# RMS-norm statistics on ScalarE: the activation function of the shared `root` helper

A Trainium2 kernel in raw Bass, reviewed for correctness before it was run.

## The reference

~~~python
import math
import jax, jax.numpy as jnp
from jax import lax
import numpy as np
D_MODEL = 1024
BATCH = 1
SEQ = 256
DEPTH = 2
DEC_BATCH = 8
DEC_SEQ = 4
PAST_LEN = 2048
PAGE_SIZE = 128
MIX_A = D_MODEL // 2
SSM_GROUP = 16
NG_A = MIX_A // SSM_GROUP
SSM_STATE = 64
MIX_B = D_MODEL - MIX_A
HD_B = 64
NH_B = MIX_B // HD_B
CHUNK = 128
MIX_WIDTH = MIX_A + MIX_B
IN_WIDTH = MIX_A + 2 * MIX_B
D_FF = ((8 * D_MODEL // 3 + 63) // 64) * 64
N_EXPERTS = 8
TOP_K = 2
D_FF_EXPERT = D_FF // 2
N_DENSE = (DEPTH + 1) // 2
N_MOE = DEPTH // 2
EPS = 1e-6
DT_MIN = 1e-3
DT_MAX = 1e-1
kernel_name = "hybrid_s5_gmlp_decoder_step"
def rmsnorm(x, g):
    xf = x.astype(jnp.float32)
    y = xf * lax.rsqrt(jnp.mean(xf * xf, axis=-1, keepdims=True) + EPS)
    return (y * g.astype(jnp.float32)).astype(x.dtype)
def layernorm(x, g, b):
    xf = x.astype(jnp.float32)
    mu = jnp.mean(xf, axis=-1, keepdims=True)
    xc = xf - mu
    var = jnp.mean(xc * xc, axis=-1, keepdims=True)
    y = xc * lax.rsqrt(var + EPS) * g.astype(jnp.float32) + b.astype(jnp.float32)
    return y.astype(x.dtype)
def _cmul(ar, ai, br, bi):
    return ar * br - ai * bi, ar * bi + ai * br
def _scan_combine(e1, e2):
    a1r, a1i, b1r, b1i = e1
    a2r, a2i, b2r, b2i = e2
    ar, ai = _cmul(a2r, a2i, a1r, a1i)
    br, bi = _cmul(a2r, a2i, b1r, b1i)
    return ar, ai, br + b2r, bi + b2i
def s5_mixer(u, h0_re, h0_im, a_re, a_im, log_dt, b_re, b_im, c_re, c_im, d_skip, w_glu, b_glu):
    bsz, L = u.shape[0], u.shape[1]
    uf = u.astype(jnp.float32)
    dt = jnp.exp(log_dt.astype(jnp.float32))[:, None]
    lam_re = a_re.astype(jnp.float32)
    lam_im = a_im.astype(jnp.float32)
    mag = jnp.exp(lam_re * dt)
    ab_re = mag * jnp.cos(lam_im * dt)
    ab_im = mag * jnp.sin(lam_im * dt)
    den = lam_re * lam_re + lam_im * lam_im
    nr = ab_re - 1.0
    q_re = (nr * lam_re + ab_im * lam_im) / den
    q_im = (ab_im * lam_re - nr * lam_im) / den
    bb_re, bb_im = _cmul(q_re[..., None], q_im[..., None],
                         b_re.astype(jnp.float32), b_im.astype(jnp.float32))
    bu_re = jnp.einsum('blgh,gph->blgp', uf, bb_re)
    bu_im = jnp.einsum('blgh,gph->blgp', uf, bb_im)
    i_re, i_im = _cmul(ab_re, ab_im, h0_re.astype(jnp.float32), h0_im.astype(jnp.float32))
    bu_re = bu_re.at[:, 0].add(i_re)
    bu_im = bu_im.at[:, 0].add(i_im)
    lam_b_re = jnp.broadcast_to(ab_re, bu_re.shape)
    lam_b_im = jnp.broadcast_to(ab_im, bu_im.shape)
    _, _, h_re, h_im = lax.associative_scan(_scan_combine, (lam_b_re, lam_b_im, bu_re, bu_im), axis=1)
    y = (jnp.einsum('blgp,ghp->blgh', h_re, c_re.astype(jnp.float32))
         - jnp.einsum('blgp,ghp->blgh', h_im, c_im.astype(jnp.float32))
         + d_skip.astype(jnp.float32) * uf)
    y = jax.nn.gelu(y)
    z = jnp.einsum('blgh,ghk->blgk', y, w_glu.astype(jnp.float32)) + b_glu.astype(jnp.float32)
    out = z[..., :SSM_GROUP] * jax.nn.sigmoid(z[..., SSM_GROUP:])
    return out.reshape(bsz, L, MIX_A).astype(u.dtype), h_re[:, -1], h_im[:, -1]
def sgu_mixer(u, v, w_s, b_s, ln_g, ln_b):
    bsz, L = u.shape[0], u.shape[1]
    u = jax.nn.gelu(u)
    v = layernorm(jax.nn.gelu(v), ln_g, ln_b)
    c = min(L, CHUNK)
    n = L // c
    mask = jnp.tril(jnp.ones((c, c), dtype=bool))
    ws = jnp.where(mask[None], w_s[:, :c, :c], 0.0)
    vc = v.reshape(bsz, n, c, NH_B, HD_B)
    s = jnp.einsum('hqk,bnkhd->bnqhd', ws, vc) + b_s[:, :c].T[None, None, :, :, None]
    out = u * s.reshape(bsz, L, NH_B, HD_B)
    return out.reshape(bsz, L, MIX_B), v
def swiglu(x, wg, wu, wd):
    return (jax.nn.silu(x @ wg) * (x @ wu)) @ wd
def moe_swiglu(x, w_router, b_router, we_gate, we_up, we_down):
    logits = (x @ w_router).astype(jnp.float32) + b_router.astype(jnp.float32)
    top_v, top_i = lax.top_k(logits, TOP_K)
    top_w = jax.nn.softmax(top_v, axis=-1)
    gates = jnp.sum(jax.nn.one_hot(top_i, N_EXPERTS, dtype=jnp.float32) * top_w[..., None], axis=-2)
    out = jnp.zeros(x.shape, jnp.float32)
    for e in range(N_EXPERTS):
        out = out + gates[..., e:e + 1] * swiglu(x, we_gate[e], we_up[e], we_down[e]).astype(jnp.float32)
    return out.astype(x.dtype)
def _trunk(x, h0_re, h0_im, norm_mix, w_in, ssm_a_re, ssm_a_im, ssm_log_dt, ssm_b_re, ssm_b_im,
           ssm_c_re, ssm_c_im, ssm_d, glu_w, glu_b, sgu_w, sgu_b, sgu_ln_g, sgu_ln_b,
           out_norm_a, out_norm_b, w_out, norm_ffn, ffn_w_gate, ffn_w_up, ffn_w_down,
           router_w, router_b, moe_w_gate, moe_w_up, moe_w_down, norm_final):
    bsz, L = x.shape[0], x.shape[1]
    new_re, new_im, new_v = [], [], []
    for layer in range(DEPTH):
        hn = rmsnorm(x, norm_mix[layer])
        z = hn @ w_in[layer]
        ua = z[..., :MIX_A].reshape(bsz, L, NG_A, SSM_GROUP)
        ub = z[..., MIX_A:MIX_A + MIX_B].reshape(bsz, L, NH_B, HD_B)
        vb = z[..., MIX_A + MIX_B:].reshape(bsz, L, NH_B, HD_B)
        ya, hr, hi = s5_mixer(ua, h0_re[layer], h0_im[layer], ssm_a_re[layer], ssm_a_im[layer],
                              ssm_log_dt[layer], ssm_b_re[layer], ssm_b_im[layer],
                              ssm_c_re[layer], ssm_c_im[layer], ssm_d[layer],
                              glu_w[layer], glu_b[layer])
        yb, vn = sgu_mixer(ub, vb, sgu_w[layer], sgu_b[layer], sgu_ln_g[layer], sgu_ln_b[layer])
        ycat = jnp.concatenate([rmsnorm(ya, out_norm_a[layer]), rmsnorm(yb, out_norm_b[layer])], axis=-1)
        x = x + ycat @ w_out[layer]
        hn2 = rmsnorm(x, norm_ffn[layer])
        if layer % 2 == 0:
            j = layer // 2
            f = swiglu(hn2, ffn_w_gate[j], ffn_w_up[j], ffn_w_down[j])
        else:
            j = layer // 2
            f = moe_swiglu(hn2, router_w[j], router_b[j], moe_w_gate[j], moe_w_up[j], moe_w_down[j])
        x = x + f
        new_re.append(hr)
        new_im.append(hi)
        new_v.append(vn)
    y = rmsnorm(x, norm_final)
    return y, jnp.stack(new_re), jnp.stack(new_im), jnp.stack(new_v)
def setup_inputs(seed: int = 0) -> dict:
    key = jax.random.key(seed)
    ks = jax.random.split(key, 40)
    f32 = jnp.float32
    nrm = lambda k, shape, s: (jax.random.normal(k, shape, f32) * s)
    n_idx = jnp.arange(SSM_STATE, dtype=f32)
    inp = {}
    inp['x_prompt'] = nrm(ks[0], (BATCH, SEQ, D_MODEL), 1.0)
    inp['x_sample'] = nrm(ks[1], (DEC_BATCH, DEC_SEQ, D_MODEL), 1.0)
    inp['state_ssm_re'] = nrm(ks[2], (DEPTH, DEC_BATCH, NG_A, SSM_STATE), 0.5)
    inp['state_ssm_im'] = nrm(ks[3], (DEPTH, DEC_BATCH, NG_A, SSM_STATE), 0.5)
    inp['norm_mix'] = 1.0 + nrm(ks[4], (DEPTH, D_MODEL), 0.02)
    inp['w_in'] = nrm(ks[5], (DEPTH, D_MODEL, IN_WIDTH), D_MODEL ** -0.5)
    inp['ssm_a_re'] = -0.5 + nrm(ks[6], (DEPTH, NG_A, SSM_STATE), 0.01)
    inp['ssm_a_im'] = math.pi * n_idx + nrm(ks[7], (DEPTH, NG_A, SSM_STATE), 0.01)
    inp['ssm_log_dt'] = jax.random.uniform(ks[8], (DEPTH, NG_A), f32, math.log(DT_MIN), math.log(DT_MAX))
    inp['ssm_b_re'] = nrm(ks[9], (DEPTH, NG_A, SSM_STATE, SSM_GROUP), (2 * SSM_GROUP) ** -0.5)
    inp['ssm_b_im'] = nrm(ks[10], (DEPTH, NG_A, SSM_STATE, SSM_GROUP), (2 * SSM_GROUP) ** -0.5)
    inp['ssm_c_re'] = nrm(ks[11], (DEPTH, NG_A, SSM_GROUP, SSM_STATE), (2 * SSM_STATE) ** -0.5)
    inp['ssm_c_im'] = nrm(ks[12], (DEPTH, NG_A, SSM_GROUP, SSM_STATE), (2 * SSM_STATE) ** -0.5)
    inp['ssm_d'] = nrm(ks[13], (DEPTH, NG_A, SSM_GROUP), 1.0)
    inp['glu_w'] = nrm(ks[14], (DEPTH, NG_A, SSM_GROUP, 2 * SSM_GROUP), SSM_GROUP ** -0.5)
    inp['glu_b'] = nrm(ks[15], (DEPTH, NG_A, 2 * SSM_GROUP), 0.02)
    inp['sgu_w'] = nrm(ks[16], (DEPTH, NH_B, CHUNK, CHUNK), CHUNK ** -0.5)
    inp['sgu_b'] = 1.0 + nrm(ks[17], (DEPTH, NH_B, CHUNK), 0.02)
    inp['sgu_ln_g'] = 1.0 + nrm(ks[18], (DEPTH, NH_B, HD_B), 0.02)
    inp['sgu_ln_b'] = nrm(ks[19], (DEPTH, NH_B, HD_B), 0.02)
    inp['out_norm_a'] = 1.0 + nrm(ks[20], (DEPTH, MIX_A), 0.02)
    inp['out_norm_b'] = 1.0 + nrm(ks[21], (DEPTH, MIX_B), 0.02)
    inp['w_out'] = nrm(ks[22], (DEPTH, MIX_WIDTH, D_MODEL), MIX_WIDTH ** -0.5)
    inp['norm_ffn'] = 1.0 + nrm(ks[23], (DEPTH, D_MODEL), 0.02)
    inp['ffn_w_gate'] = nrm(ks[24], (N_DENSE, D_MODEL, D_FF), D_MODEL ** -0.5)
    inp['ffn_w_up'] = nrm(ks[25], (N_DENSE, D_MODEL, D_FF), D_MODEL ** -0.5)
    inp['ffn_w_down'] = nrm(ks[26], (N_DENSE, D_FF, D_MODEL), D_FF ** -0.5)
    inp['router_w'] = nrm(ks[27], (N_MOE, D_MODEL, N_EXPERTS), D_MODEL ** -0.5)
    inp['router_b'] = nrm(ks[28], (N_MOE, N_EXPERTS), 0.01)
    inp['moe_w_gate'] = nrm(ks[29], (N_MOE, N_EXPERTS, D_MODEL, D_FF_EXPERT), D_MODEL ** -0.5)
    inp['moe_w_up'] = nrm(ks[30], (N_MOE, N_EXPERTS, D_MODEL, D_FF_EXPERT), D_MODEL ** -0.5)
    inp['moe_w_down'] = nrm(ks[31], (N_MOE, N_EXPERTS, D_FF_EXPERT, D_MODEL), D_FF_EXPERT ** -0.5)
    inp['norm_final'] = 1.0 + nrm(ks[32], (D_MODEL,), 0.02)
    return inp
def reference(x_prompt, x_sample, state_ssm_re, state_ssm_im, norm_mix, w_in, ssm_a_re, ssm_a_im,
              ssm_log_dt, ssm_b_re, ssm_b_im, ssm_c_re, ssm_c_im, ssm_d, glu_w, glu_b, sgu_w, sgu_b,
              sgu_ln_g, sgu_ln_b, out_norm_a, out_norm_b, w_out, norm_ffn, ffn_w_gate, ffn_w_up,
              ffn_w_down, router_w, router_b, moe_w_gate, moe_w_up, moe_w_down, norm_final):
    weights = (norm_mix, w_in, ssm_a_re, ssm_a_im, ssm_log_dt, ssm_b_re, ssm_b_im, ssm_c_re, ssm_c_im,
               ssm_d, glu_w, glu_b, sgu_w, sgu_b, sgu_ln_g, sgu_ln_b, out_norm_a, out_norm_b, w_out,
               norm_ffn, ffn_w_gate, ffn_w_up, ffn_w_down, router_w, router_b, moe_w_gate, moe_w_up,
               moe_w_down, norm_final)
    h0 = jnp.zeros((DEPTH, x_prompt.shape[0], NG_A, SSM_STATE), jnp.float32)
    y_prompt, ssm_re_prompt, ssm_im_prompt, _ = _trunk(x_prompt, h0, h0, *weights)
    y_sample, ssm_re_sample, ssm_im_sample, sgu_v_sample = _trunk(x_sample, state_ssm_re, state_ssm_im, *weights)
    return (y_prompt, y_sample, ssm_re_prompt, ssm_im_prompt, ssm_re_sample, ssm_im_sample, sgu_v_sample)
_drawn_inputs = setup_inputs
def setup_inputs(seed=0):
    import zlib
    import numpy as np
    out = dict(_drawn_inputs(seed))
    spreads = {}
    factors = {'ssm_a_re': 63.54,
     'sgu_ln_g': 8.311,
     'sgu_ln_b': 8.06,
     'router_b': 4.583,
     'norm_final': 20.478,
     'sgu_b': 2.677}
    for name, (base, spread) in spreads.items():
        noise = np.random.default_rng([zlib.crc32(name.encode()), seed]).standard_normal(out[name].shape)
        drawn = base * np.exp(spread * noise) if base else spread * noise
        out[name] = __import__('jax').numpy.asarray(drawn.astype(out[name].dtype))
    for name, factor in factors.items():
        out[name] = (out[name] * factor).astype(out[name].dtype)
    return out
~~~

## The kernel before

This version passed the check below.

Parts that the change does not touch are left out, as marked.

~~~python
from contextlib import ExitStack
import numpy as np
import concourse.bass as bass
from concourse import mybir
F32 = mybir.dt.float32
F32R = mybir.dt.float32r
I32 = mybir.dt.int32
U32 = mybir.dt.uint32
ALU = mybir.AluOpType
ACT = mybir.ActivationFunctionType
AX = mybir.AxisListType
P = 128
DEPTH = 2
DM = 1024
KT = DM // P
BS, LS = 8, 4
NSAMP = BS * LS
NPROMPT = 256
T = NSAMP + NPROMPT
CH = 4
NCS = NSAMP // CH
NCP = NPROMPT // CH
NCH = NCS + NCP
TILES = [(0, NSAMP), (NSAMP, P), (NSAMP + P, P)]
MIX = DM // 2
MT = MIX // P
IN_W = 3 * MIX
NG, GH, NST = 32, 16, 64
NP = NG // 2
NH, HD = 8, 64
QC = 128
FF = 1376
FT = 11
NE = 8
EPS = 1e-6
PIECES = 4
FCH = [(0, 512), (512, 1024), (1024, FF)]
MAXPASS = 3
TAB = MAXPASS * NE + 1
TWO_PI = 6.283185307179586
C1 = 6.28125
C2 = TWO_PI - C1
ROUND = 12582912.0
PI_SAFE = 3.1415925
COLS = {}
# ... lines 46 to 51 left out
NCOL = _at
X_OUT = [0, 24]
X_DENSE = [8, 16]
X_MOE = 32
NRAW, NSPLIT = 6, 9
HALF_CHUNKS = 33
DENSE = 2 * HALF_CHUNKS
SHIFT = 6
assert (DENSE + SHIFT) % NSPLIT == 0 and DENSE % NRAW == 0
POOL_SLOTS = (3, 7)
MPAIRS = 5
NSLOT = 9
SLOT = 2 * FF
LEAD = KT
PER = 2 * KT + FT
STEPS = ([("up", k) for k in range(KT)] + [("gate", 0), ("gate", 1), ("gate", 2)]
         + [("down", k) for k in range(FT)] + [("gate", k) for k in range(3, KT)])
LAST_STEPS = [s for s in STEPS if s[0] != "gate"]
POOL_STEPS = (12, 15, 18, 21, 25)
POOL_LEAD = (2, 5)
ACT_AHEAD, LOW_AHEAD = 5, 4
SCATTER_BANK = (3, 4, 5, 6, 7, 6, 7, 6)
# ... lines 74 to 82 left out
PAIR_LOWS = {p: moe_lows(LEAD + 2 * PER, p) - moe_lows(LEAD, p) for p in (False, True)}
# ... lines 84 to 93 left out
def build(nc, x_d, consts_d, cols_d, misc_d, w_in_d, w_out_d, b_d, c_d, glu_d, ln_d, wst_d, wss_d,
# ... lines 95 to 97 left out
    with ctx:
        def sb(name, n, dt=F32):
            return ctx.enter_context(nc.sbuf_tensor(name, [P, n], dt))
        def sem(name):
            return ctx.enter_context(nc.semaphore(name))
        def over(*tensors):
            with ExitStack() as inner:
                return [inner.enter_context(nc.sbuf_tensor(name, [P, n], dt)) for name, n, dt in tensors]
# ... lines 106 to 108 left out
        G = sb("G", KT * IN_W)
# ... lines 110 to 112 left out
        U = sb("U", KT * FF)
# ... lines 114 to 116 left out
        D = sb("D", FT * DM)
        Md, = over(("Md", 2 * FT * T + KT * T, F32R))
        Me, = over(("Me", 10016, F32R))
        M = sb("M", 11584)
# ... lines 121 to 125 left out
        misc = sb("misc", 72)
        rs = sb("rs", 2 * T)
        sg = sb("sg", 2 * T)
        fin = sb("fin", 2 * NP * NCS)
        finp = sb("finp", 2 * NP)
        a4 = sb("a4", 2 * NP)
        hb2 = sb("hb2", DEPTH * 4)
        eps = sb("eps", 1)
        ni_sb = sb("ni_sb", 1, I32)
        x = xb[:, :].rearrange("p (k t) -> p k t", t=T)
# ... lines 136 to 149 left out
        BT = U[:, 0:4096].rearrange("p (r n s) -> p r n s", r=2, n=NP)
        CPX = U[:, 4096:9216].rearrange("p (r n s f) -> p r n s f", r=2, n=NP, s=CH + 1)
# ... lines 152 to 159 left out
        BPX = D[:, 0:4096].rearrange("p (r n s f) -> p r n s f", r=2, s=CH, n=NP)
# ... lines 161 to 177 left out
        S = M[:, 4096:6432].rearrange("p (r n c) -> p r n c", r=2, n=NP)
# ... lines 179 to 245 left out
        ps = ctx.enter_context(nc.psum_tensor("ps", [P, 8, 512], F32))
        def bank(b, n=T, at=0):
            return ps[:, b, at:at + n]
        def tok_bank(n):
# ... lines 250 to 411 left out
                wait_low(sp, n - NRAW)
            load_in(0)
            for l in range(DEPTH):
                sp.wait_ge(bt_mm, 8 * (l + 1))
                sp.wait_ge(k_ready, l + 1)
                sp.wait_ge(cp_ready, l + 1)
                sp.wait_ge(rot_ready, l + 1)
                sp.wait_ge(st_ready, 2 * (l + 1))
                load_out(l)
                sp.wait_ge(ub_mm, 4 * (l + 1))
                if l == 0:
                    for n in range(DENSE):
                        if n >= NRAW:
                            raw_free(n)
                        kind, a, kh, r, w = dense_chunk(n)
                        f0 = n // HALF_CHUNKS * FF
                        if kind == "down":
                            src = ffn_d_d[0, f0 + a * P:f0 + a * P + r, :]
                            dst = raw_slot(n)[0:r, 0:w]
                        else:
                            f0 += 2 * P * a
                            src = (ffn_g_d if kind == "gate" else ffn_u_d)[0].rearrange("(k p) f -> p k f", p=P)
                            if a < MPAIRS:
                                src = src[:, 4 * kh:4 * kh + 4, f0:f0 + 2 * P]
                                dst = raw_slot(n)[:, 0:w].rearrange("p (k f) -> p k f", k=4)
                            else:
                                src = src[:, :, f0:f0 + rows(FT - 1)]
                                dst = raw_slot(n)[:, 0:w].rearrange("p (k f) -> p k f", k=KT)
                        sp.dma_start(dst, src).then_inc(raw_in[n % NRAW], 16)
                    load_in(1)
            def load_expert_chunk(e, row, step, n, i=None):
                kind, k = step
                r, w = extent(step)
                src = down_rows[bass.ds(row + k * P, r), :] if kind == "down" else (
                    moe_g_d if kind == "gate" else moe_u_d)[e, k * P:k * P + r, :]
                if n >= NSLOT:
                    sp.wait_ge(w_used, upto(i, 2 * PER, n - NSLOT + 1))
                sp.dma_start(raw_half(n)[0:r, 0:w], src).then_inc(w_in_slot[n % NSLOT], 16)
            for n in range(4):
                load_expert_chunk(0, 0, step_of(n), n)
            sp.wait_ge(y_mm, 4 * DEPTH)
            for n in range(4, 8):
                load_expert_chunk(0, 0, step_of(n), n)
            sp.wait_ge(glu_mm, 4 * DEPTH)
            load_expert_chunk(0, 0, step_of(8), 8)
            sp.wait_ge(ni_ready, 1)
            more = sp.value_load(ni_sb[0:1, 0:1], min_val=NE // 2 - 1, max_val=MAXPASS * NE // 2 - 1)
            def load_pair(i, last):
                experts = [(i * 2 + e) % NE for e in range(2 if last else 3)]
                rows_at = [sp.snap(experts[e] * FF) for e in range(2)]
                for n in range(NSLOT, NSLOT + 2 * PER - (PER - len(LAST_STEPS) + 1 if last else 0)):
                    step = step_of(n, LEAD + PER if last else None)
                    e = (n - LEAD) // PER + (step[0] == "gate")
                    load_expert_chunk(experts[e], rows_at[e % 2], step, n, i)
            with sp.Fori(0, more) as i:
                load_pair(i, False)
            load_pair(more, True)
            for k in range(KT):
                sp.wait_ge(h_ready, 40 + k + 1)
                sp.dma_start(y_d[:, k, :], h[:, k, :]).then_inc(out_done, 16)
            sp.wait_ge(out_done, 16 * KT)
        @block.gpsimd
        def _(pool):
            n_chain = [0]
            def link(ins):
                n_chain[0] += 1
                ins.then_inc(pool_chain, 1)
                pool.wait_ge(pool_chain, n_chain[0])
            def low(n):
                r, w = dense_chunk(n)[3:]
                hi, lo = split_slot(n)
                pool.wait_ge(hi_done, n + 1)
                pool.tensor_tensor(lo[0:r, 0:w], raw_slot(n)[0:r, 0:w], hi[0:r, 0:w].bitcast(F32),
                                   ALU.subtract).then_inc(lo_pool, 1)
            def moe_low(n, i=None, last=None):
                r, w = extent(step_of(n, last))
                hi, lo = halves(n)
                pool.wait_ge(w_hi, upto(i, 2 * PER, n + 1))
                pool.tensor_tensor(lo[0:r, 0:w], raw_half(n)[0:r, 0:w], hi[0:r, 0:w].bitcast(F32),
                                   ALU.subtract).then_inc(w_lo_pool, 1)
            for l in range(DEPTH):
                if l:
                    pool.wait_ge(chunk_used, DENSE)
                pool.memset(M[:, 0:2048], 0.0).then_inc(set_ready, 1)
                pool.memset(S[:, :, :, NCS:NCS + 1], 0.0).then_inc(set_ready, 1)
                pool.wait_ge(a_ready, l + 1)
                er, ei = sv(12), sv(13)
                pool.memset(rot[:, 0, :, 0:1], 1.0)
                link(pool.memset(rot[:, 1, :, 0:1], 0.0))
                n = 1
                while n < NCP:
                    lo_r, lo_i = rot[:, 0, :, 0:n], rot[:, 1, :, 0:n]
                    hi_r, hi_i = rot[:, 0, :, n:2 * n], rot[:, 1, :, n:2 * n]
                    t1 = rt1[:, 0:NP * n].rearrange("p (a b) -> p a b", b=n)
                    t2 = rt2[:, 0:NP * n].rearrange("p (a b) -> p a b", b=n)
                    pool.tensor_tensor(t1, bc(ei, n), lo_i, ALU.mult)
                    pool.tensor_tensor(t2, bc(ei, n), lo_r, ALU.mult)
                    pool.tensor_tensor(hi_r, bc(er, n), lo_r, ALU.mult)
                    link(pool.tensor_tensor(hi_i, bc(er, n), lo_i, ALU.mult))
                    pool.tensor_tensor(hi_r, hi_r, t1, ALU.subtract)
                    last = pool.tensor_tensor(hi_i, hi_i, t2, ALU.add)
                    n *= 2
                    if n == NCP:
                        last.then_inc(rot_ready, 1)
                        break
                    link(last)
                    pool.tensor_tensor(sv(14), er, er, ALU.mult)
                    pool.tensor_tensor(sv(15), ei, ei, ALU.mult)
                    link(pool.tensor_tensor(sv(16), er, ei, ALU.mult))
                    pool.tensor_tensor(er, sv(14), sv(15), ALU.subtract)
                    link(pool.tensor_tensor(ei, sv(16), sv(16), ALU.add))
                pool.wait_ge(const_in, 32)
                pool.wait_ge(mix_in, 96 * (l + 1))
                up_b = upper.unsqueeze(1).to_broadcast([P, NH, QC])
                pool.tensor_tensor(wst, wst, up_b, ALU.mult).then_inc(wst_ready, 1)
                up_s = upper[0:NSAMP, 0:NSAMP].unsqueeze(1).to_broadcast([NSAMP, NH, NSAMP])
                pool.tensor_tensor(wssv, wssv, up_s, ALU.mult).then_inc(wst_ready, 1)
                pool.wait_ge(c_in, 32 * (l + 1))
                link(pool.tensor_scalar(CPX[:, 1, :, 0, :], CPX[:, 1, :, 0, :], -1.0, None, ALU.mult))
                ar, ai = bc(sv(10), 32), bc(sv(11), 32)
                for s in range(CH):
                    re, ni = CPX[:, 0, :, s, :], CPX[:, 1, :, s, :]
                    re1, ni1 = CPX[:, 0, :, s + 1, :], CPX[:, 1, :, s + 1, :]
                    pool.tensor_tensor(ct1, ai, ni, ALU.mult)
                    pool.tensor_tensor(ct2, ai, re, ALU.mult)
                    pool.tensor_tensor(re1, ar, re, ALU.mult)
                    link(pool.tensor_tensor(ni1, ar, ni, ALU.mult))
                    pool.tensor_tensor(re1, re1, ct1, ALU.add)
                    last = pool.tensor_tensor(ni1, ni1, ct2, ALU.subtract)
                    if s < CH - 1:
                        link(last)
                    else:
                        last.then_inc(cp_ready, 1)
                pool.wait_ge(vn_ready, 3 * l + 1)
                pool.dma_start(vn_d[l], v[0:NSAMP, 0, :]).then_inc(vn_out, 16)
                pool.wait_ge(cp_ready, l + 1)
                diag = ct1.rearrange("p n f -> p (n f)").rearrange("p (q f) -> p q f", q=MT)
                for k in range(MT):
                    last = pool.tensor_scalar(diag[:, k, :], ident, col(l, "ssm_d", k), None, ALU.mult)
                link(last)
                pool.wait_ge(kc_ready, 4 * (l + 1))
                pool.tensor_tensor(Kt[:, :, 0, :], Kt[:, :, 0, :], diag, ALU.add).then_inc(k_ready, 1)
                pool.wait_ge(fin_ready, l + 1)
                pool.dma_start(ss_d[l], fin[:, :]).then_inc(fin_out, 16)
                pool.dma_start(sp_d[l], finp[:, :]).then_inc(fin_out, 16)
                for n in range(DENSE if l == 0 else 0):
                    if by_pool(n):
                        low(n)
            pool.wait_ge(fin_out, 32 * DEPTH)
            pool.wait_ge(vn_out, 16 * DEPTH)
            for n in range(LEAD + LOW_AHEAD):
                if moe_by_pool(n):
                    moe_low(n)
            pool.wait_ge(ni_ready, 1)
            more = pool.value_load(ni_sb[0:1, 0:1], min_val=NE // 2 - 1, max_val=MAXPASS * NE // 2 - 1)
            def pair(i, end):
                for n in range(LEAD + LOW_AHEAD, (end + len(LAST_STEPS)) if end else LEAD + 2 * PER + LOW_AHEAD):
                    if moe_by_pool(n):
                        moe_low(n, i, end)
            with pool.Fori(0, more) as i:
                pair(i, None)
            pair(more, LEAD + PER)
        @block.scalar
        def _(act):
            def squares(src, dst, k0, wait):
                for k in range(src.shape[1]):
                    wait(k)
                    act.activation(dst[:, k0 + k, :], src[:, k, :], ACT.Square).then_inc(sq_ready, 1)
            def root(n, b, width, slot):
                act.wait_ge(ms_mm, n + 1)
                act.activation(rs[:, slot * T:(slot + 1) * T], bank(b), ACT.Sqrt, bias=eps[:, 0:1],
                               scale=1.0 / width).then_inc(sd_ready, 1)
            def high(n):
                r, w = dense_chunk(n)[3:]
                act.wait_ge(raw_in[n % NRAW], 16 * (n // NRAW + 1))
                if n >= NSPLIT:
                    act.wait_ge(chunk_used, n - NSPLIT + 1)
                act.activation(split_slot(n)[0][0:r, 0:w], raw_slot(n)[0:r, 0:w], ACT.Copy).then_inc(hi_done, 1)
            def moe_high(n, i=None, last=None):
                r, w = extent(step_of(n, last))
                act.wait_ge(w_in_slot[n % NSLOT], upto(i, 16 * (2 * PER // NSLOT), 16 * (n // NSLOT + 1)))
                act.activation(halves(n)[0][0:r, 0:w], raw_half(n)[0:r, 0:w], ACT.Copy).then_inc(w_hi, 1)
            def hidden_act(hf, p):
                n = (MPAIRS + 1) * hf + p
                nb, r = (2, P) if p < MPAIRS else (1, rows(FT - 1))
                buf = (sg, rs)[n % 2][0:r, 0:nb * T].rearrange("p (b t) -> p b t", b=nb)
                act.wait_ge(chunk_used, HALF_CHUNKS * hf + min(4 * p + 4, 4 * MPAIRS + 2))
                if n >= 2:
                    act.wait_ge(hidl_ready, n - 1)
                act.activation(buf, ps[0:r, 4 * (p % 2):4 * (p % 2) + nb, 0:T], ACT.Silu).then_inc(silu_ready, 1)
                act.wait_ge(hid_ready, n + 1)
                act.activation(hid_h[0:r, 2 * p:2 * p + nb, :], buf, ACT.Copy).then_inc(hidh_ready, 1)
            act.wait_ge(dve_chain, 1)
            for l in range(DEPTH):
                def gelu_v(t):
                    n = TILES[t][1]
                    act.wait_ge(v_mm, 3 * l + t + 1)
                    act.activation(v[0:n, t, :], ps[0:n, t, :], ACT.Gelu_apprx_tanh).then_inc(v_ready, 1)
                if l:
                    squares(x, h, 0, lambda k: act.wait_ge(xadd, X_DENSE[1] + k + 1))
                act.wait_ge(cols_in, 16)
                if l:
                    act.wait_ge(chunk_used, DENSE)
                act.activation(sv(0), col(l, "log_dt", 0, 16), ACT.Exp).then_inc(dt_ready, 1)
                act.wait_ge(th_ready, l + 1)
                act.activation(sv(3), sv(1), ACT.Exp)
                act.activation(sv(4), sv(1), ACT.Exp, scale=float(CH)).then_inc(mag_ready, 1)
                act.wait_ge(ang_ready, l + 1)
                act.activation(sv(7), sv(5), ACT.Sin)
                act.activation(sv(8), sv(6), ACT.Sin).then_inc(trig_ready, 1)
                if l == 0:
                    act.wait_ge(x_in, 16)
                    squares(x, h, 0, lambda k: None)
                root(4 * l, 0, DM, 0)
                for q in range(MT):
                    act.wait_ge(ua_mm, 4 * l + q + 1)
                    act.activation(ua[:, q, :], bank(q), ACT.Copy).then_inc(ua_ready, 1)
                if l:
                    act.wait_ge(vn_out, 16)
                act.wait_ge(ua_ready, 4 * (l + 1))
                for lag in range(CH):
                    for pp in range(4):
                        us = act.activation(ust[32 * lag:32 * lag + 32, :, pp, :],
                                            ua[32 * pp:32 * pp + 32, :, :].rearrange(
                                                "p q (c j) -> p q c j", j=CH)[:, :, :, CH - 1 - lag], ACT.Copy)
                    if lag == CH // 2 - 1:
                        gelu_v(0)
                us.then_inc(ust_ready, 1)
                gelu_v(1)
                gelu_v(2)
                for n in range(2 * MT):
                    r, q = divmod(n, MT)
                    act.wait_ge(bt_mm, 8 * l + n + 1)
                    act.activation(BT[:, r, 4 * q:4 * q + 4, :],
                                   ps[:, n % 4, :].rearrange("p (n s) -> p n s", n=4),
                                   ACT.Copy).then_inc(bt_ready, 1)
                act.wait_ge(var_ready, l + 1)
                act.activation(std, stat[:, :, 1], ACT.Sqrt, bias=eps[:, 0:1]).then_inc(std_ready, 1)
                for q in range(MT):
                    act.wait_ge(s_mm, 4 * l + q + 1)
                    quad = ps[:, 4:8, :] if q % 2 == 0 else ps[:, 0:4, :]
                    for r in range(2):
                        ss = act.activation(sraw[r][:, 4 * q:4 * q + 4, :], quad[:, :, r * NCH:(r + 1) * NCH], ACT.Copy)
                    ss.then_inc(s_ready, 1)
                for q in range(MT):
                    act.wait_ge(ub_mm, 4 * l + q + 1)
                    act.activation(ub[:, q, :], bank(q), ACT.Gelu_apprx_tanh).then_inc(ub_ready, 1)
                act.wait_ge(k_mm, l + 1)
                for pp in range(4):
                    a, b = 32 * pp, 32 * pp + 32
                    act.activation(Kt[a:b, :, :, a:b], ps[a:b, 0, :].rearrange("p (q s f) -> p q s f", q=MT, s=CH),
                                   ACT.Copy).then_inc(kc_ready, 1)
                for q in range(MT):
                    act.wait_ge(y_mm, 4 * l + q + 1)
                    act.activation(ua[:, q, :], bank((1, 2, 0, 1)[q]), ACT.Gelu_apprx_tanh).then_inc(y_ready, 1)
                squares(ub, h, MT, lambda k: act.wait_ge(yb_ready, 4 * l + k + 1))
                for q in range(MT):
                    act.wait_ge(glu_mm, 4 * l + q + 1)
                    if q >= 2:
                        act.wait_ge(ya_ready, 4 * l + q - 1)
                    act.activation(sg[:, (q % 2) * T:(q % 2 + 1) * T], bank(2 if q % 2 == 0 else 0),
                                   ACT.Tanh, bias=hb2[:, 4 * l + q:4 * l + q + 1],
                                   scale=0.5).then_inc(th2_ready, 1)
                root(4 * l + 1, 4, MIX, 1)
                squares(ua, h, 0, lambda k: act.wait_ge(ya_ready, 4 * l + k + 1))
                root(4 * l + 2, 5, MIX, 0)
                if l == 0:
                    high(0)
                    act.wait_ge(y_mm, 4)
                    for n in range(1, 5):
                        high(n)
                if l:
                    for n in range(4):
                        moe_high(n)
                for k in range(KT):
                    act.wait_ge(xadd, X_OUT[l] + k + 1)
                    act.activation(sq2[:, k, :], x[:, k, :], ACT.Square).then_inc(sq_ready, 1)
                    if l and k < 4:
                        moe_high(k + 4)
                if l == 0:
                    root(3, 6, DM, 0)
                    for k in range(KT):
                        act.wait_ge(h_ready, 16 + k + 1)
                        act.activation(h_h[:, k, :], h[:, k, :], ACT.Copy).then_inc(hh_ready, 1)
                    act.wait_ge(wo_mm, 8)
                    for n in range(5, DENSE + NSPLIT):
                        if n >= NSPLIT:
                            hf, c = divmod(n - NSPLIT, HALF_CHUNKS)
                            if c < 4 * MPAIRS and c % 4 == 3:
                                hidden_act(hf, c // 4)
                            elif c == 4 * MPAIRS + 1:
                                hidden_act(hf, MPAIRS)
                        if n < DENSE:
                            high(n)
            act.wait_ge(lg_mm, 1)
            act.activation(rms, ps[:, 7, 24:27], ACT.Sqrt, bias=eps[:, 0:1], scale=1.0 / DM).then_inc(rms_ready, 1)
            act.activation(warm, eps[:, 0:1], ACT.Exp)
            act.wait_ge(vn_out, 32)
            act.wait_ge(inv_ready, 1)
            for n in range(6):
                src, f = tok_bank(n)
                t, w = n // 2, TILES[n // 2][1]
                act.activation(tok_h[0:w, t, f], src, ACT.Copy, scale=inv[0:w, t:t + 1]).then_inc(tokh_ready, 1)
            act.wait_ge(d_ready, 1)
            act.activation(e1, cn, ACT.Exp).then_inc(e_ready, 1)
            def gathered(r):
                return ps[:, (4, 3, 5, 4)[r], :].rearrange("p (k s) -> p k s", s=2 * P)
            for r in range(4):
                act.wait_ge(gather_mm, r + 1)
                both = ps[:, 3 + r, :].rearrange("p (k s) -> p k s", s=2 * P)
                act.activation(hg_h[0][:, 2 * r:2 * r + 2, :], both[:, :, 0:P], ACT.Copy)
                act.activation(hg_h[1][:, 2 * r:2 * r + 2, :], both[:, :, P:2 * P], ACT.Copy).then_inc(hgh_ready, 1)
            for n in range(LEAD, LEAD + ACT_AHEAD):
                moe_high(n)
            act.wait_ge(ni_ready, 1)
            more = act.value_load(ni_sb[0:1, 0:1], min_val=NE // 2 - 1, max_val=MAXPASS * NE // 2 - 1)
            def one(i, a, last, final):
                n0, steps, end = expert(a, last)
                d0 = steps.index(("down", 0))
                ends = LEAD + PER if final else None
                for q in range(len(steps)):
                    if q == 0:
                        act.wait_ge(w_used, upto(i, 2 * PER, n0))
                        for b, (f0, f1) in enumerate(FCH):
                            act.activation(he[:, f0:f1], ps[:, b, 0:f1 - f0], ACT.Silu).then_inc(esilu_ready, 1)
                    if q == KT and a == 1 and not last:
                        act.wait_ge(w_used, upto(i, 2 * PER, n0 + KT))
                        act.activation(hg_h[1], stage, ACT.Copy).then_inc(hgbh_ready, 1)
                    if q == d0 - (not last):
                        for b in range(3):
                            act.wait_ge(etr_mm, each(i, a, 3, b + 1))
                            m = 4 if b < 2 else 2
                            hh = act.activation(het_h[:, 4 * b:4 * b + m, :],
                                                ps[:, 3 + b, 0:m * P].rearrange("p (k s) -> p k s", s=P), ACT.Copy)
                            if b == 2:
                                r = rows(FT - 1)
                                hh = act.activation(het_h[0:r, FT - 1, :], ps[0:r, 5, 2 * P:3 * P], ACT.Copy)
                            hh.then_inc(heth_ready, 1)
                    if a == 0 and not final and q - d0 in (5, 6, 9, 10):
                        r = (5, 6, 9, 10).index(q - d0)
                        act.wait_ge(gather_mm, i * 4 + 4 + r + 1)
# ... lines 753 to 775 left out
        def _(pe):
            def mean_sum(src, k0, n, b, need):
                for k in range(n):
                    pe.wait_ge(sq_ready, need + k + 1)
                    mm = pe.matmul(bank(b), ones, src[:, k0 + k, :], start=(k == 0), stop=(k == n - 1))
                mm.then_inc(ms_mm, 1)
            def split_mm(out, w_hi, w_lo, x_hi, x_lo, start, stop):
# ... lines 783 to 786 left out
            for l in range(DEPTH):
                mean_sum(h, 0, KT, 0, 24 * l)
                for q in range(MT):
                    for k in range(KT):
                        if q == 0:
                            pe.wait_ge(h_ready, 24 * l + k + 1)
                            pe.wait_ge(w_in_in[k // 4], 16 * (l + 1))
                        mm = pe.matmul(bank(q), w_in[:, k, q * P:(q + 1) * P], h[:, k, :],
                                       start=(k == 0), stop=(k == KT - 1))
                    mm.then_inc(ua_mm, 1)
# ... lines 797 to 804 left out
                for n in range(2 * MT):
# ... lines 806 to 812 left out
                    for pp in range(4):
                        mm = pe.transpose(bank(n % 4, P, pp * P), BPX[:, r, 4 * q + pp, :, :], ident)
                    mm.then_inc(bt_mm, 1)
                pe.wait_ge(bt_ready, 8 * (l + 1))
                pe.wait_ge(ust_ready, l + 1)
                for q in range(MT):
                    if q >= 2:
                        pe.wait_ge(s_ready, 4 * l + q - 1)
                    for pp in range(4):
                        for r in range(2):
                            mm = pe.matmul(bank(4 * ((q + 1) % 2) + pp, NCH, r * NCH),
                                           BT[:, r, 4 * q + pp, :], ust[:, q, pp, :], start=True, stop=True)
                    mm.then_inc(s_mm, 1)
                pe.wait_ge(w_in_in[3], 16 * (l + 1))
                for q in range(MT):
                    pe.wait_ge(s_ready, 4 * (l + 1))
                    for k in range(KT):
                        mm = pe.matmul(bank(q), w_in[:, k, MIX + q * P:MIX + (q + 1) * P], h[:, k, :],
                                       start=(k == 0), stop=(k == KT - 1))
                    mm.then_inc(ub_mm, 1)
# ... lines 833 to 863 left out
                for q in range(MT):
# ... lines 865 to 869 left out
                    uv = ua[:, q, :].rearrange("p (c j) -> p c j", j=CH)
                    yv = bank(b).rearrange("p (c j) -> p c j", j=CH)
                    for s in range(CH):
                        pe.matmul(yv[:, :, s:CH], Kt[:, q, s, :], uv[:, :, 0:CH - s],
# ... lines 874 to 885 left out
                for q in range(MT):
# ... lines 887 to 891 left out
                    for z in range(2):
                        b = [1, 2][z] if q % 2 == 0 else [3, 0][z]
                        mm = pe.matmul(bank(b), glu[:, q, z, :], ua[:, q, :], start=True, stop=True)
                    mm.then_inc(glu_mm, 1)
                mean_sum(h, 0, MT, 5, 24 * l + 12)
# ... lines 897 to 912 left out
                def out_mean(k):
                    pe.wait_ge(sq_ready, 16 + k + 1)
                    return pe.matmul(bank(6), ones, sq2[:, k, :], start=(k == 0), stop=(k == KT - 1))
                out_bank = ((0, 1, 2, 3, 0, 1, 2, 3), (0, 1, 4, 6, 0, 1, 0, 1))[l]
                for m in range(4):
                    for k in range(MT, KT):
                        if m == 0:
                            pe.wait_ge(h_ready, 24 * l + 8 + k - MT + 1)
                            pe.wait_ge(w_out_in[k // 2], 16 * (l + 1))
                        pe.matmul(bank(out_bank[m]), w_out[:, k, m * P:(m + 1) * P], h[:, k, :],
                                  start=(k == MT), stop=False, skip_group_check=True)
                for m in range(KT):
                    if m >= 4:
                        pe.wait_ge(xadd, X_OUT[l] + (m - 3 if m < 6 or l == 0 else m - 1))
                    for k in tuple(range(MT)) + (() if m < 4 else tuple(range(MT, KT))):
                        if m == 0:
                            pe.wait_ge(h_ready, 24 * l + 8 + MT + k + 1)
                            pe.wait_ge(w_out_in[k // 2], 16 * (l + 1))
                        mm = pe.matmul(bank(out_bank[m]), w_out[:, k, m * P:(m + 1) * P], h[:, k, :],
                                       start=(m >= 4 and k == 0), stop=(k == (MT - 1 if m < 4 else KT - 1)),
                                       skip_group_check=True)
# ... lines 934 to 936 left out
                if l == 0:
                    out_mean(KT - 1).then_inc(ms_mm, 1)
                    for hf in range(2):
# ... lines 940 to 962 left out
                        for kk in range(FT):
# ... lines 964 to 967 left out
                            for m in range(KT):
                                if kk == 0 and m % 4 == 0:
                                    pe.wait_ge(hid_ready, (MPAIRS + 1) * hf + MPAIRS + m // 4)
                                f = slice(m * P, (m + 1) * P)
                                mm = split_mm(bank(m), w_hi[0:r, f], w_lo[0:r, f], hid_h[0:r, kk, :],
                                              hid_l[0:r, kk, :], kk == 0, kk == FT - 1)
                                if kk == FT - 1 and m < KT - 1:
# ... lines 975 to 991 left out
            def gather(r, b):
                for k in (2 * r, 2 * r + 1):
                    for t in (1, 2, 0):
                        n = TILES[t][1]
                        for z, part in enumerate((tok_h, tok_l)):
                            mm = pe.matmul(bank(b, 2 * P, (k % 2) * 2 * P), part[0:n, t, k * P:(k + 1) * P],
                                           oh[0:n, t, :], start=(t == 1 and z == 0), stop=(t == 0 and z == 1))
                mm.then_inc(gather_mm, 1)
# ... lines 1000 to 1012 left out
            def scatter(k, i, a, gathers):
# ... lines 1014 to 1023 left out
                b = SCATTER_BANK[k]
                pe.matmul(bank(b), ye_h[:, f], sgt, start=True, stop=False)
                pe.matmul(bank(b), ye_l[:, f], sgt, start=False, stop=True).then_inc(sc_mm, 1)
            pe.wait_ge(oh_ready, 1)
            for r in range(4):
# ... lines 1029 to 1035 left out
            def one(i, a, last, final):
                n0, steps, _ = expert(a, last)
                gathers = a == 0 and not final
                for q, (kind, k) in enumerate(steps):
# ... lines 1040 to 1059 left out
                    if kind == "down":
# ... lines 1061 to 1076 left out
                        if k == 1:
                            pe.wait_ge(goh_ready, each(i, a, 1, 1))
                            for t in (1, 2, 0):
                                t0, n = TILES[t]
                                mm = pe.transpose(bank(3, n, t0), goh[0:n, t, :], ident[0:n, 0:n])
                            mm.then_inc(gtr_mm, 1)
                        if gathers and k in (4, 5, 8, 9):
# ... lines 1084 to 1104 left out
        def _(dve):
# ... lines 1106 to 1110 left out
            def tt(o, a, b, op):
                return dve.tensor_tensor(o, a, b, op)
            def normalise(n, slot, pairs):
                dve.wait_ge(sd_ready, n)
                r = rs[:, slot * T:(slot + 1) * T]
                link(dve.reciprocal(r, r))
                for dst, src, gain in pairs:
                    dve.scalar_tensor_tensor(dst, src, gain, r, ALU.mult, ALU.mult).then_inc(h_ready, 1)
            def add_to_x(k, b):
                tt(x[:, k, :], x[:, k, :], bank(b), ALU.add).then_inc(xadd, 1)
            def low(n):
                r, w = dense_chunk(n)[3:]
# ... lines 1123 to 1130 left out
            def hidden_dve(hf, p):
                n = (MPAIRS + 1) * hf + p
                nb, r = (2, P) if p < MPAIRS else (1, rows(FT - 1))
                buf = (sg, rs)[n % 2][0:r, 0:nb * T].rearrange("p (b t) -> p b t", b=nb)
                b0 = 4 * (p % 2) + 2
                dve.wait_ge(silu_ready, n + 1)
                tt(buf, buf, ps[0:r, b0:b0 + nb, 0:T], ALU.mult).then_inc(hid_ready, 1)
                dve.wait_ge(hidh_ready, n + 1)
                tt(hid_l[0:r, 2 * p:2 * p + nb, :], buf, hid_h[0:r, 2 * p:2 * p + nb, :].bitcast(F32),
                   ALU.subtract).then_inc(hidl_ready, 1)
            link(dve.memset(eps[:, :], EPS))
            dve.wait_ge(cols_in, 16)
            for l in range(DEPTH):
                dve.tensor_scalar(hb2[:, 4 * l:4 * l + 4], col(l, "glu_b2", 0, 4), 0.5, None, ALU.mult)
            for l in range(DEPTH):
# ... lines 1146 to 1289 left out
                for q in range(MT):
                    dve.wait_ge(th2_ready, 4 * l + q + 1)
                    s_ = sg[:, (q % 2) * T:(q % 2 + 1) * T]
                    link(dve.tensor_scalar(s_, s_, 0.5, 0.5, ALU.mult, ALU.add))
                    dve.scalar_tensor_tensor(ua[:, q, :], bank(1 if q % 2 == 0 else 3), col(l, "glu_b1", q), s_,
                                             ALU.add, ALU.mult).then_inc(ya_ready, 1)
                dve.wait_ge(ya_ready, 4 * (l + 1))
                for slot, n, src, gain, k0 in ((1, 2, ub, "out_norm_b", MT), (0, 3, ua, "out_norm_a", 0)):
                    r = rs[:, slot * T:(slot + 1) * T]
                    dve.wait_ge(sd_ready, 4 * l + n)
                    link(dve.reciprocal(r, r))
# ... lines 1301 to 1425 left out
            def one(i, a, last, final):
# ... lines 1427 to 1430 left out
                for q in range(len(steps)):
# ... lines 1432 to 1459 left out
                    if q == d0 + 2:
                        dve.wait_ge(gtr_mm, each(i, a, 1, 1))
                        dve.tensor_reduce(gslot, bank(3), AX.X, ALU.add)
                        dve.tensor_scalar(sgt, bank(3), 0.0, None, ALU.is_gt).then_inc(sgt_ready, 1)
                    if gathers and q - d0 in (5, 6, 9, 10):
                        r = (5, 6, 9, 10).index(q - d0)
# ... lines 1466 to 1499 left out
def kernel(**inputs):
# ... lines 1501 to 1554 left out
    for name, a in d.items():
        a = np.ascontiguousarray(a)
        arrays[f"in_{name}"] = a
        args.append(nc.dram_tensor(f"in_{name}", list(a.shape), F32, kind="ExternalInput").ap())
    outs = {"y": (P, KT, T), "sp": (DEPTH, P, 2 * NP), "ss": (DEPTH, P, 2 * NP * NCS), "vn": (DEPTH, NSAMP, MIX)}
    for name, shape in outs.items():
        args.append(nc.dram_tensor(f"out_{name}", list(shape), F32, kind="ExternalOutput").ap())
# ... lines 1562 to 1573 left out
~~~

## The change

The helper `root` turns each summed square in PSUM into the per-token scale that the RMS norms use. The change has ScalarE evaluate `Abs_reciprocal_sqrt` of `scale * sum + eps` in a single activation, so the inverse root comes straight out of the table. Bank, slot, bias, scale and semaphore increment stay as they were, so the schedule around the helper is unchanged.

~~~diff
--- before.py
+++ after.py
@@ -578,9 +578,9 @@
                     wait(k)
                     act.activation(dst[:, k0 + k, :], src[:, k, :], ACT.Square).then_inc(sq_ready, 1)
             def root(n, b, width, slot):
                 act.wait_ge(ms_mm, n + 1)
-                act.activation(rs[:, slot * T:(slot + 1) * T], bank(b), ACT.Sqrt, bias=eps[:, 0:1],
+                act.activation(rs[:, slot * T:(slot + 1) * T], bank(b), ACT.Abs_reciprocal_sqrt, bias=eps[:, 0:1],
                                scale=1.0 / width).then_inc(sd_ready, 1)
             def high(n):
                 r, w = dense_chunk(n)[3:]
                 act.wait_ge(raw_in[n % NRAW], 16 * (n // NRAW + 1))
~~~

## The check

The check is the build for the chip, then a run in the instruction-level simulator with its race detector on. The run must end, and the outputs must be finite and agree with the reference within bounds. The ways it can end:

A. it passes
B. a data race: two accesses to the same memory (SBUF, PSUM or DRAM) that nothing orders, a PSUM bank conflict among them
C. a semaphore race: a wait that different increments can meet, or an increment or clear that is not ordered with a wait and can change what the wait sees
D. deadlock or hang: instructions wait on each other for ever, whether the build finds the cycle, the simulator stops, or the run times out
E. NaN or inf turns up in an output or on the way
F. wrong values: finite, but they differ from the reference by more than the check allows
G. a read of memory that was never written or still holds another tile's data, or an access out of bounds
H. the build refuses the kernel: no space, an operand or instruction that the hardware rules do not allow, or a check of the builder such as low-precision accumulation
I. the chip stops the program with an error

## The review, before the run

**Ordering.** Only the function argument of one `act.activation` changes.
- The write to `rs` still follows `act.wait_ge(ms_mm, n + 1)`, still increments `sd_ready` once, and still reads the same bank.
- Every wait and count elsewhere matches the version that passed. No new race, PSUM conflict, semaphore ambiguity or deadlock can come from this.
- Shapes, dtypes and written bytes are identical, and `eps` is written before ACT starts (`act.wait_ge(dve_chain, 1)`).

**Build.** The Trainium skill's "ScalarE: Activation LUTs" page warns about `Rsqrt` and `Reciprocal`. It does not list `Abs_reciprocal_sqrt`, so a refusal or a missing simulator entry remains possible. A new table set may also be needed, against a limit of eight per NEFF.

**Who reads `rs`.** This is the place that deserves the least trust. The consumer `normalise` still does `link(dve.reciprocal(r, r))` and then multiplies by `r`. The out-norm loop also keeps `link(dve.reciprocal(r, r))`.

The old chain was Sqrt, then reciprocal, giving 1/rms. The new chain is 1/rms, then reciprocal, giving rms. Each affected norm now multiplies by rms where it should divide. That covers both mix norms, all four out norms and the layer 0 FFN norm. The final norm's `root` call is probably in omitted lines. The layer 1 MoE norm is separate: `act.activation(rms, ps[:, 7, 24:27], ACT.Sqrt, ...)` is untouched.

**Magnitudes, late prompt tokens.**
- Layer 0 mix norm: x has rms about 1, so multiplying and dividing nearly agree.
- `sgu_ln_g` is scaled by 8.311, so v is about 8.3. The spatial sum late in a chunk has variance near 69, plus about 7 from `sgu_b`. With E[gelu²] near 0.42, the mean square of yb is about 32.
- The correct norm gives rms 1. This one gives 5.7 × 5.7 = 32, and x after `w_out` is about 22.
- The layer 0 FFN norm gives 22² ≈ 480. `silu(g) * u` is then about 0.7 × 480² ≈ 1.6e5, and x becomes about 1.6e5.
- The layer 1 mix norm gives about 2.7e10. The LayerNorm on v brings that branch back to 8.3, because it uses its own `std` with Sqrt. But u stays near 2e10, so yb is about 1.6e11.
- The layer 1 out norm squares that to about 2.7e22, and x becomes about 2e22.
- `act.activation(sq2[:, k, :], x[:, k, :], ACT.Square)` then needs about 4e44. fp32 ends at 3.4e38, so `sq2` holds inf.

The chain grows roughly as the sixteenth power of the layer 0 residual, so moderate errors in these estimates do not save it. A residual above about 12 already overflows the 1024-term sum, and roughly the second half of each 128-token chunk exceeds that.

**After the overflow.** The MoE norm takes sqrt(inf), and its inverse is 0, so the expert branch may stay finite with zero activations. If the final norm uses `root`, it gets 1/sqrt(inf) = 0, `dve.reciprocal` returns inf, and `y` for those tokens is infinite.

Sample tokens have only four positions, so yb is near 1.8. They stay finite but are far from the reference. If the overflow were clamped somewhere, the failure would therefore be plain wrong values.

**Checked safe.** The reuse of `rs` in `hidden_act` is unaffected. The MoE trip count has its `min_val`/`max_val` range and does not depend on the changed ordering. The gelu and tanh arguments saturate without producing NaN.

Chances: A 1%, B 1%, C 0%, D 1%, E 56%, F 27%, G 1%, H 11%, I 2%.

Forecast: E.

## The result

The version produced NaN or inf.

~~~text
NonfiniteError: dt.float32@xb_set:[[2304, 128], [1, 288]]_acted has 11826 nonfinite elements, 32.080078125%
~~~

## Why

**The fault.** The value in `rs` changed its meaning on the producing side only. `root` now writes `ACT.Abs_reciprocal_sqrt` of `scale * sum + eps`, which by its name is 1/rms. The printed readers still expect rms. `normalise` runs `link(dve.reciprocal(r, r))` and then `dve.scalar_tensor_tensor(dst, src, gain, r, ALU.mult, ALU.mult)`. The out-norm loop on VectorE has the same reciprocal.

Inverting 1/rms gives rms. Each of these norms therefore multiplies its input by rms instead of dividing by it. A vector of size s leaves at about s², where it should leave at about 1.

**How the message comes about.** The named pattern `[[2304, 128], [1, 288]]` has a row of 2304 = 8 × 288 elements, which is `KT * T`, and covers one 288-token slice. Its 128 × 288 = 36864 elements, times 32.08 %, are the 11826 reported. The name holds `xb`, and `x` is a view of `xb`. The suffix `_acted` fits an activation.

In the printed ScalarE code, slices of `x` are read only for `ACT.Square`, in three places:
- `squares(x, h, 0, ...)` at the head of layer 0 reads the raw input, with rms near 1.
- The same call in layer 1 reads `x` after the dense FFN, estimated at 1e5.
- The loop that writes `sq2[:, k, :]` runs after the out projection in each layer.

A square overflows fp32 only above |x| of about 1.8e19. In layer 0 the `sq2` loop sees `x` near 22. Its layer 1 turn fits:
- The layer 0 out norm squares 5.7 to about 32, and `x` is about 22.
- The FFN norm gives about 480, and the gated product takes `x` to about 1.6e5.
- The layer 1 mix norm gives about 2.7e10.
- The layer 1 out norm squares about 1.6e11, and `x` reaches about 2e22, whose square is about 4e44.

The share agrees roughly. If most elements of an affected token overflow, 11826 / 128 is about 92 of 288 tokens. Taking the estimate back through its sixteenth power, a layer 0 residual above about 14 is needed. That puts the affected tokens in roughly the last 40 % of each prompt chunk, about 100 tokens.

**Repair.** None is shown. The smallest is to put `ACT.Sqrt` back in `root`. That is the version before the change, which passed, and it cures the arithmetic. The other repair keeps the new function and drops the reciprocal at every reader of the `root` result, those in omitted lines included (not run). Its accuracy, and the chain counts after removing the `link` calls, would need checking.

`bias=eps[:, 0:1]`, `scale=1.0 / width`, the bank, the slot and the `sd_ready` increment have nothing to do with it. The MoE statistic, `act.activation(rms, ps[:, 7, 24:27], ACT.Sqrt, ...)`, was not changed.

**Not settled.** The message names no layer and no slice index. The layer 1 placement rests on the estimates. The run also does not show the new function's values directly. The build did not refuse it.

## On a chip

Yes: the double inversion is in the instructions themselves, so a chip that evaluates the new function as its name says would also multiply by rms and give wrong results, with overflow to inf where the magnitudes pass the fp32 range. No page shown names this function, so its table on the chip is not confirmed. This rests on the code and on the Trainium skill's "ScalarE: Activation LUTs", which gives an ACTIVATE as `func(scale * in + bias)` in fp32; no chip run is shown.

## The review in hindsight

The forecast was right in letter and cause. The deciding step was to leave the changed line and read the consumers: "The consumer `normalise` still does `link(dve.reciprocal(r, r))` and then multiplies by `r`." Carrying magnitudes through both layers then separated E from F. The first norm alone, with input rms near 1, would barely show the fault. Only the repeated squaring passes the fp32 limit, and the review named the `sq2` square as the place, which fits the tool's message.

The section "After the overflow" followed infinities on to `y`. The check stopped at an intermediate activation, so that path was not needed. Keeping 27 % on wrong values allowed for a clamp that no printed line contains. The 11 % on a refused build was reasonable, since no line or page showed whether the function is accepted.

## What to carry to other kernels

When a change moves an inverse, a root or a scale into the instruction that produces a buffer, list every reader of that buffer and check that the same operation was removed there. Unchanged waits, shapes and semaphore counts say nothing about the meaning of the value. To choose between wrong values and inf, carry the magnitude through every layer: a norm that multiplies by its own rms squares the size of its input, and a later `Square` overflows fp32 above about 1.8e19.
